# A change to a kernel

A Trainium2 kernel in Tile. Each change is traced through the code before it is run; then its result is given, and at the end why.

## The reference

~~~python
import math
import jax, jax.numpy as jnp
from jax import lax
import numpy as np
D_MODEL = 1024
BATCH = 1
SEQ = 512
DEPTH = 1
N_HEADS = 8
HEAD_DIM = 64
V_DIM = 2 * HEAD_DIM
QK_WIDTH = N_HEADS * 2 * HEAD_DIM
ATTN_WIDTH = N_HEADS * V_DIM
LRU_WIDTH = D_MODEL
LRU_BLOCKS = 8
LRU_BLOCK = LRU_WIDTH // LRU_BLOCKS
CONV_WIDTH = 4
LRU_C = 8.0
D_FF = 4 * D_MODEL
N_BUCKETS = 32
MAX_DISTANCE = 128
Q_BLOCK = 128
EPS = 1e-6
IN_WIDTH = 3 * QK_WIDTH // 2 * 0 + QK_WIDTH + QK_WIDTH + ATTN_WIDTH + 2 * LRU_WIDTH + 2 * D_MODEL
kernel_name = 'hybrid_diffattn_rglru_gated_block'
def rmsnorm(x, g):
    x32 = x.astype(jnp.float32)
    y = x32 * lax.rsqrt(jnp.mean(jnp.square(x32), axis=-1, keepdims=True) + EPS)
    return (y * g.astype(jnp.float32)).astype(x.dtype)
def rel_bucket(n):
    max_exact = N_BUCKETS // 2
    n = jnp.maximum(n, 0)
    nf = jnp.maximum(n, 1).astype(jnp.float32)
    large = max_exact + (jnp.log(nf / max_exact) / math.log(MAX_DISTANCE / max_exact)
                         * (N_BUCKETS - max_exact)).astype(jnp.int32)
    large = jnp.minimum(large, N_BUCKETS - 1)
    return jnp.where(n < max_exact, n, large)
def diff_attention(q, k, v, q_g, k_g, rel_bias, lam, subln_g, lambda_init):
    B, S = q.shape[0], q.shape[1]
    q = rmsnorm(q, q_g)
    k = rmsnorm(k, k_g)
    nb = S // Q_BLOCK
    qb = jnp.transpose(q.reshape(B, nb, Q_BLOCK, N_HEADS, 2, HEAD_DIM), (1, 0, 2, 3, 4, 5))
    k_pos = jnp.arange(S, dtype=jnp.int32)
    scale = HEAD_DIM ** -0.5
    bias_tab = rel_bias.astype(jnp.float32)
    def one_block(args):
        q_blk, blk = args
        q_pos = blk * Q_BLOCK + jnp.arange(Q_BLOCK, dtype=jnp.int32)
        rel = q_pos[:, None] - k_pos[None, :]
        bias = jnp.transpose(bias_tab[rel_bucket(rel)], (2, 0, 1))
        logits = jnp.einsum('bqhcd,bkhcd->bhcqk', q_blk, k).astype(jnp.float32) * scale
        logits = logits + bias[None, :, None]
        logits = jnp.where(rel >= 0, logits, -jnp.inf)
        p = jax.nn.softmax(logits, axis=-1)
        attn = p[:, :, 0] - lam * p[:, :, 1]
        return jnp.einsum('bhqk,bkhe->bqhe', attn.astype(v.dtype), v)
    out = lax.map(one_block, (qb, jnp.arange(nb, dtype=jnp.int32)))
    out = jnp.transpose(out, (1, 0, 2, 3, 4)).reshape(B, S, N_HEADS, V_DIM)
    out = rmsnorm(out, subln_g) * (1.0 - lambda_init)
    return out.reshape(B, S, ATTN_WIDTH)
def rg_lru_branch(xr, gr, conv_w, conv_b, w_a, b_a, w_x, b_x, lru_lambda):
    B, S, W = xr.shape
    gate = jax.nn.gelu(gr)
    xpad = jnp.pad(xr, ((0, 0), (CONV_WIDTH - 1, 0), (0, 0)))
    xc = conv_b
    for tap in range(CONV_WIDTH):
        xc = xc + xpad[:, tap:tap + S] * conv_w[tap]
    xblk = xc.reshape(B, S, LRU_BLOCKS, LRU_BLOCK)
    r = jax.nn.sigmoid(jnp.einsum('bsne,nef->bsnf', xblk, w_a) + b_a).reshape(B, S, W)
    i = jax.nn.sigmoid(jnp.einsum('bsne,nef->bsnf', xblk, w_x) + b_x).reshape(B, S, W)
    log_a = -LRU_C * r.astype(jnp.float32) * jax.nn.softplus(-lru_lambda.astype(jnp.float32))
    a = jnp.exp(log_a)
    mult = jnp.sqrt(-jnp.expm1(2.0 * log_a))
    b = mult * (i * xc).astype(jnp.float32)
    def combine(c1, c2):
        a1, b1 = c1
        a2, b2 = c2
        return a1 * a2, a2 * b1 + b2
    _, h = lax.associative_scan(combine, (a, b), axis=1)
    return (h.astype(xr.dtype)) * gate
def setup_inputs(seed: int = 0) -> dict:
    key = jax.random.key(seed)
    ks = jax.random.split(key, 24)
    f32 = jnp.float32
    nrm = lambda k, shape, scale: jax.random.normal(k, shape, f32) * scale
    gain = lambda k, shape: 1.0 + 0.05 * jax.random.normal(k, shape, f32)
    x = jax.random.normal(ks[0], (BATCH, SEQ, D_MODEL), f32)
    u = jax.random.uniform(ks[15], (DEPTH, LRU_WIDTH), f32, minval=0.9, maxval=0.999)
    a0 = u ** (1.0 / LRU_C)
    lru_lambda = jnp.log(a0) - jnp.log1p(-a0)
    return {
        'x': x,
        'norm_mix_g': gain(ks[1], (DEPTH, D_MODEL)),
        'w_in': nrm(ks[2], (DEPTH, D_MODEL, IN_WIDTH), D_MODEL ** -0.5),
        'q_norm_g': gain(ks[3], (DEPTH, HEAD_DIM)),
        'k_norm_g': gain(ks[4], (DEPTH, HEAD_DIM)),
        'lambda_q1': nrm(ks[5], (DEPTH, HEAD_DIM), 0.1),
        'lambda_k1': nrm(ks[6], (DEPTH, HEAD_DIM), 0.1),
        'lambda_q2': nrm(ks[7], (DEPTH, HEAD_DIM), 0.1),
        'lambda_k2': nrm(ks[8], (DEPTH, HEAD_DIM), 0.1),
        'subln_g': gain(ks[9], (DEPTH, V_DIM)),
        'conv_w': nrm(ks[10], (DEPTH, CONV_WIDTH, LRU_WIDTH), CONV_WIDTH ** -0.5),
        'conv_b': nrm(ks[11], (DEPTH, LRU_WIDTH), 0.02),
        'w_rg_a': nrm(ks[12], (DEPTH, LRU_BLOCKS, LRU_BLOCK, LRU_BLOCK), LRU_BLOCK ** -0.5),
        'b_rg_a': nrm(ks[13], (DEPTH, LRU_BLOCKS, LRU_BLOCK), 0.02),
        'w_rg_x': nrm(ks[14], (DEPTH, LRU_BLOCKS, LRU_BLOCK, LRU_BLOCK), LRU_BLOCK ** -0.5),
        'b_rg_x': nrm(ks[16], (DEPTH, LRU_BLOCKS, LRU_BLOCK), 0.02),
        'lru_lambda': lru_lambda,
        'w_proj_attn': nrm(ks[17], (DEPTH, ATTN_WIDTH, D_MODEL), ATTN_WIDTH ** -0.5),
        'w_proj_rnn': nrm(ks[18], (DEPTH, LRU_WIDTH, D_MODEL), LRU_WIDTH ** -0.5),
        'w_out': nrm(ks[19], (DEPTH, D_MODEL, D_MODEL), D_MODEL ** -0.5),
        'norm_mlp_g': gain(ks[20], (DEPTH, D_MODEL)),
        'w_up': nrm(ks[21], (DEPTH, D_MODEL, D_FF), D_MODEL ** -0.5),
        'w_down': nrm(ks[22], (DEPTH, D_FF, D_MODEL), D_FF ** -0.5),
        'rel_bias': nrm(ks[23], (N_BUCKETS, N_HEADS), 0.5),
    }
def reference(x, norm_mix_g, w_in, q_norm_g, k_norm_g, lambda_q1, lambda_k1, lambda_q2, lambda_k2,
              subln_g, conv_w, conv_b, w_rg_a, b_rg_a, w_rg_x, b_rg_x, lru_lambda,
              w_proj_attn, w_proj_rnn, w_out, norm_mlp_g, w_up, w_down, rel_bias):
    B, S, _ = x.shape
    offs = np.cumsum([QK_WIDTH, QK_WIDTH, ATTN_WIDTH, LRU_WIDTH, LRU_WIDTH, D_MODEL]).tolist()
    for l in range(DEPTH):
        lambda_init = 0.8 - 0.6 * math.exp(-0.3 * l)
        h = rmsnorm(x, norm_mix_g[l])
        proj = jnp.einsum('bsd,de->bse', h, w_in[l])
        q, k, v, xr, gr, g_attn, g_rnn = jnp.split(proj, offs, axis=-1)
        q = q.reshape(B, S, N_HEADS, 2, HEAD_DIM)
        k = k.reshape(B, S, N_HEADS, 2, HEAD_DIM)
        v = v.reshape(B, S, N_HEADS, V_DIM)
        lam = (jnp.exp(jnp.sum(lambda_q1[l].astype(jnp.float32) * lambda_k1[l].astype(jnp.float32)))
               - jnp.exp(jnp.sum(lambda_q2[l].astype(jnp.float32) * lambda_k2[l].astype(jnp.float32)))
               + lambda_init)
        attn_out = diff_attention(q, k, v, q_norm_g[l], k_norm_g[l], rel_bias, lam, subln_g[l], lambda_init)
        rnn_out = rg_lru_branch(xr, gr, conv_w[l], conv_b[l], w_rg_a[l], b_rg_a[l],
                                w_rg_x[l], b_rg_x[l], lru_lambda[l])
        y_attn = jnp.einsum('bse,ed->bsd', attn_out, w_proj_attn[l])
        y_rnn = jnp.einsum('bse,ed->bsd', rnn_out, w_proj_rnn[l])
        merged = jax.nn.sigmoid(g_attn) * y_attn + jax.nn.sigmoid(g_rnn) * y_rnn
        x = x + jnp.einsum('bsd,de->bse', merged, w_out[l])
        h2 = rmsnorm(x, norm_mlp_g[l])
        up = jnp.square(jax.nn.relu(jnp.einsum('bsd,df->bsf', h2, w_up[l])))
        x = x + jnp.einsum('bsf,fd->bsd', up, w_down[l])
    return x
_drawn_inputs = setup_inputs
def setup_inputs(seed=0):
    import zlib
    import numpy as np
    out = dict(_drawn_inputs(seed))
    spreads = {}
    factors = {'k_norm_g': 2.701, 'lambda_q1': 64.0, 'lambda_k2': 3.396, 'b_rg_a': 64.0, 'b_rg_x': 39.255}
    for name, (base, spread) in spreads.items():
        noise = np.random.default_rng([zlib.crc32(name.encode()), seed]).standard_normal(out[name].shape)
        drawn = base * np.exp(spread * noise) if base else spread * noise
        out[name] = __import__('jax').numpy.asarray(drawn.astype(out[name].dtype))
    for name, factor in factors.items():
        out[name] = (out[name] * factor).astype(out[name].dtype)
    return out
~~~

## The kernel

This version passes the check below. Parts that the changes do not touch are left out, as marked.

~~~python
# ... lines 1 to 4 stand in the diff
import concourse.tile as tile
from concourse import mybir
from concourse.masks import make_identity
from concourse._compat import with_exitstack
F32 = mybir.dt.float32
F32R = mybir.dt.float32r
I32 = mybir.dt.int32
AF = mybir.ActivationFunctionType
ALU = mybir.AluOpType
AX = mybir.AxisListType
ORDER = mybir.DependencyInfo(mybir.DependencyClass.NoSync, mybir.DependencyReason.DATA)
P = 128
S = 512
DM = 1024
NT = S // P
KT = DM // P
NH = 8
DFF = 4096
EPS = 1e-6
# ... lines 24 to 30 left out
def tile_block(ctx: ExitStack, tc: tile.TileContext, x, w_in, w_rga, w_rgx, w_pa, w_pr, w_o,
# ... lines 32 to 35 left out
    wp = ctx.enter_context(tc.tile_pool(name="wp", bufs=3))
    hp = ctx.enter_context(tc.tile_pool(name="hp", bufs=1))
    sm = ctx.enter_context(tc.tile_pool(name="sm", bufs=4))
# ... lines 39 to 44 left out
    nb = {"acc": 3, "at": 5}
    last = {}
    class InOrder:
        def __init__(self, engine):
            self.engine = engine
        def __getattr__(self, op):
            f = getattr(self.engine, op)
            def go(*a, **k):
                ins = f(*a, **k)
                i = ins.ins if hasattr(ins, "ins") else ins
                if self.engine in last:
                    tc.add_manual_dep(i, last[self.engine], ORDER, reason="order")
                last[self.engine] = i.name
                return ins
            return go
    V, A, G, T = InOrder(nc.vector), InOrder(nc.scalar), InOrder(nc.gpsimd), nc.tensor
    def psum(tag):
        return pp.tile([P, 512], F32, tag=tag, name=tag, bufs=nb[tag])
# ... lines 63 to 66 left out
    class Weights:
        def __init__(self, ahead, raws):
            self.reqs, self.raw, self.units, self.shift = [], [], [], []
# ... lines 70 to 75 left out
        def fetch(self):
            while len(self.raw) < min(len(self.reqs), len(self.units) + self.raws):
                src, a = self.reqs[len(self.raw)]
                raw = wp.tile([P, a, 1024 // a], F32, tag="wraw", name="wraw", bufs=2)
                nc.sync.dma_start(raw, src.rearrange("p (k c) -> p k c", k=a))
                self.raw.append(raw)
        def cast(self, late=None):
            assert slots[0] > 0
# ... lines 84 to 86 left out
            raw, a = self.raw[n], self.reqs[n][1]
            hi, lo = weight_pair(self.shift[n])
            A.copy(hi, raw)
            self.units.append((hi, lo))
            def rest():
                V.tensor_tensor(out=lo, in0=raw, in1=hi.bitcast(F32), op=ALU.subtract)
                self.raw[n] = None
                self.fetch()
            if late is None:
                rest()
# ... lines 97 to 101 left out
        def get(self):
            if len(self.units) == self.pos:
                self.cast()
            self.pos += 1
            return self.units[self.pos - 1]
        def free(self):
# ... lines 108 to 112 left out
    def split(hi, lo, src, scale=None):
# ... lines 114 to 119 left out
    def cols_proj(ws, acts, done, by_col=False, nu=2):
        kn = 4 * nu
        going.append(1)
        if by_col:
            us, ps = [ws.get() for _ in range(nu)], []
# ... lines 125 to 140 left out
        ps = [psum("acc"), psum("acc")]
# ... lines 142 to 160 left out
    def fill_in(filler, amount):
        owed[0] += amount
        while owed[0] > 0:
            got = next(filler, None)
# ... lines 165 to 179 left out
        V.tensor_scalar(out=t, in0=ss, scalar1=1.0 / n, scalar2=EPS, op0=ALU.mult, op1=ALU.add)
# ... lines 181 to 184 left out
            self.b = hp.tile([P, 2 * S + 48], F32R, tag="tail", name="tail")[:, :2 * S].rearrange("p (k s) -> p k s", s=S)
# ... lines 186 to 208 left out
    OQ, OK_, OV, OX, OG, OGA, OGR = (j * DM for j in range(7))
# ... lines 210 to 233 left out
    summed = [{p: dp.tile([P, 1024], F32, name=f"up{n}{p}") for p in ("M5", "M7", "M6", "M4")} for n in range(2, 8, 2)]
    def weight_sums(behind):
        t = stg.tile([P, 1024], F32, name="sum")
# ... lines 237 to 249 left out
    def gate_out(dst, j, ps, rb=None):
        u = unit("gate", F32)
        for c in range(2):
            src = ps[c]
            if rb is not None:
                src = u[:, c, :]
# ... lines 256 to 258 left out
    with tc.tile_pool(name="p1", bufs=1) as p1:
# ... lines 260 to 265 left out
        ssq = p1.tile([P, S], F32, name="ssq")
# ... lines 267 to 286 left out
        ps = [[psum("at"), psum("at")] for z in range(2)]
# ... lines 288 to 301 left out
        def two(k, zs=(0, 1)):
            for z in zs:
                for c in range(2):
                    w = ws[z][k // 4]
                    cs = slice(c * P, (c + 1) * P)
                    mm3(ps[z][c], (w[0][:, k % 4, cs], w[1][:, k % 4, cs]), (hu[0][:, k, :], hu[1][:, k, :]), k == 0, k == KT - 1)
# ... lines 308 to 315 left out
        late = []
# ... lines 317 to 340 left out
    V.tensor_scalar(out=qg, in0=smt[:, C_QG:C_QG + 1], scalar1=0.125, scalar2=None, op0=ALU.mult)
    kg = smt[:, C_KG:C_KG + 1]
    sg = cp.tile([P, 1], F32, name="sg")
    V.tensor_scalar(out=sg, in0=smt[:, C_SG:C_SG + 1], scalar1=1.0 - LAMBDA_INIT, scalar2=None, op0=ALU.mult)
    hb = cp.tile([P, 16], F32, name="hb")
    V.tensor_scalar(out=hb, in0=smt[:, C_BA:C_BA + 16], scalar1=0.5, scalar2=None, op0=ALU.mult)
# ... lines 347 to 352 left out
    wk = es_at.enter_context(tc.tile_pool(name="wk", bufs=1, reuse_waits="tile"))
    t2 = {n: wk.tile([P, 2], F32, name=n) for n in ("ls", "le")}
# ... lines 355 to 358 left out
    def toep_in(h):
        toep[h] = wk.tile([P, S], F32, tag="toep", name="toep", bufs=2)
        t0 = trep[h][0:1, :]
# ... lines 362 to 374 left out
    def bias_table():
# ... lines 376 to 386 left out
        for (c0, n), o in zip(parts, ohs):
            ps = psum("at")
# ... lines 389 to 402 left out
        V.tensor_tensor(out=pv, in0=lv[:, :, 0, :], in1=lv[:, :, 1, :], op=ALU.mult)
        ls, le = t2["ls"], t2["le"]
        V.tensor_reduce(out=ls, in_=pv, axis=AX.X, op=ALU.add)
        A.activation(le, ls, AF.Exp)
        V.scalar_tensor_tensor(out=lneg, in0=le[:, 1:2], scalar=-LAMBDA_INIT, in1=le[:, 0:1], op0=ALU.add, op1=ALU.subtract)
    def softplus():
        lam = smt[:, C_LM:C_LM + KT]
        ab, e, den, s, s2, po, tmp, mx = t8
        V.tensor_scalar(out=mx, in0=lam, scalar1=-1.0, scalar2=0.0, op0=ALU.mult, op1=ALU.max)
        V.memset(po, 1.0 / 17.0)
        A.activation(ab, lam, AF.Abs)
        A.activation(e, ab, AF.Exp, scale=-1.0)
        yield
        V.tensor_scalar(out=den, in0=e, scalar1=2.0, scalar2=None, op0=ALU.add)
# ... lines 417 to 419 left out
        V.tensor_tensor(out=s, in0=e, in1=tmp, op=ALU.mult)
        yield
        V.tensor_tensor(out=s2, in0=s, in1=s, op=ALU.mult)
# ... lines 423 to 428 left out
        V.tensor_tensor(out=tmp, in0=po, in1=s, op=ALU.mult)
        yield
        V.scalar_tensor_tensor(out=den, in0=tmp, scalar=2.0, in1=mx, op0=ALU.mult, op1=ALU.add)
        yield
        V.tensor_scalar(out=sp[:, 0, :], in0=den, scalar1=-4.0, scalar2=None, op0=ALU.mult)
        V.tensor_scalar(out=sp[:, 1, :], in0=den, scalar1=2.0, scalar2=None, op0=ALU.mult)
        yield
    def qkv_pair(j, qk, v):
# ... lines 437 to 455 left out
        def turn(qi, qn, gsc, hh):
            ps = psum("at")
# ... lines 458 to 479 left out
        banks = {o: [] for o in (OQ, OK_, OV)}
        qn = {o: [] for o in (OQ, OK_)}
        pend, half = [], []
        for o, qi, gsc in ((OK_, 1, kg), (OQ, 0, qg), (OV, None, None)):
            for t, cost in enumerate(proj(o, banks[o])):
                half.append(None)
                ready = half.pop(0) if len(half) > 2 else None
# ... lines 487 to 506 left out
    def attention(fills, qks, vs, pads):
# ... lines 508 to 537 left out
        def soft_b(s):
# ... lines 539 to 543 left out
            r2 = sm.tile([P, 1], F32, tag="r2", name="r2")
# ... lines 545 to 547 left out
        def turn(s):
# ... lines 549 to 580 left out
        def post_b(h):
            of, sq = st["of", h]
            ps = psum("at")
# ... lines 584 to 604 left out
        def at(step, f, *a):
# ... lines 606 to 642 left out
    def rnn_chunk(j, rp):
# ... lines 644 to 653 left out
        def conv(px):
# ... lines 655 to 667 left out
            def tail():
# ... lines 669 to 688 left out
        def gates(cs):
            for c in cs:
                t = 2 * j + c
                th = []
                for z in range(2):
                    ps = psum("at")
# ... lines 695 to 746 left out
    def y_rnn(mh):
        act = lambda k: (R[k][:, 0, :], R[k][:, 1, :])
        firsts = []
        for j in range(4):
# ... lines 751 to 762 left out
            if j == 1:
                ps = [[psum("acc"), psum("acc")] for _ in firsts]
# ... lines 765 to 792 left out
    with tc.tile_pool(name="rp", bufs=1, reuse_waits="tile") as rp:
# ... lines 794 to 796 left out
        def tick(cost):
# ... lines 798 to 802 left out
            while side and spare[0] > 0:
                spare[0] -= 1
                side.pop(0)()
# ... lines 806 to 808 left out
        for j in range(4):
            conv, gelu, gates, lru = rnn_chunk(j, rp)
            for n, cost in enumerate(cols_proj(wb, h_act, keep.append)):
                if pend and n == 2:
                    pend[0]((0,))
                if pend and n == 4:
                    pend[0]((1,))
                    side.extend(pend[1]())
                    pend = None
                tick(cost)
            side[:0] = conv(keep.pop())
            for cost in cols_proj(wb, h_act, keep.append):
                tick(cost)
            side.extend(gelu(keep.pop()))
# ... lines 823 to 827 left out
        side.extend(pend[1]())
        wa.ahead = 2
        while side:
# ... lines 831 to 837 left out
    nb = {"acc": 8}
    fin = ctx.enter_context(tc.tile_pool(name="fin", bufs=1, reuse_waits="tile"))
# ... lines 840 to 842 left out
    x2 = fin.tile([P, KT, S], F32, name="x2")
    for k in range(0, KT, 2):
        nc.sync.dma_start(x2[:, k:k + 2, :], x[:, k * S:(k + 2) * S].rearrange("p (k s) -> p k s", s=S))
    r2 = fin.tile([P, S], F32, name="r2")
    scratch = fin.tile([P, 4, S], F32, tag="us1", name="scratch")
    V.tensor_copy(onesr, ones)
    ssq = scratch[:, 1, :]
    owing, late = [], []
    def hi_part(dst, src):
        A.copy(dst[:, 0], src)
    def lo_part(dst, src):
        V.tensor_tensor(out=dst[:, 1], in0=src, in1=dst[:, 0].bitcast(F32), op=ALU.subtract)
    def sums_to(fs, a21, a11, a22, a12):
        for m, (x, y, op) in enumerate(((a21, a22, ALU.subtract), (fs[:, 0], a11, ALU.subtract), (a11, a21, ALU.subtract), (a12, fs[:, 1], ALU.add))):
            V.tensor_tensor(out=fs[:, m], in0=x, in1=y, op=op)
    def merged(j):
        def done(ps):
            q = [fin.tile([P, 2, 256], F32, tag=f"q{j % 2 * 2 + c}", name="q") for c in range(2)]
            d = h2[:, :, j]
            for c in range(2):
                t = 2 * j + c
                V.tensor_tensor(out=x2[:, t, :], in0=ps[c], in1=x2[:, t, :], op=ALU.add)
                A.activation(q[c], x2[:, t, :].rearrange("p (u s) -> p u s", u=2), AF.Copy, scale=smt[:, C_G2 + t:C_G2 + t + 1])
# ... lines 866 to 868 left out
            def sums():
                fs = fin.tile([P, 4, 256], F32, tag="fs", name="fs")
                sums_to(fs, *(q[m // 2][:, m % 2] for m in (1, 0, 3, 2)))
                if j == 3:
                    late.append(lambda: hi_part(d[:, :, 4:8], fs))
                else:
                    hi_part(d[:, :, 4:8], fs)
                late.append(lambda: lo_part(d[:, :, 4:8], fs))
            def squares():
                for c in range(2):
                    t = 2 * j + c
                    sq = ssq if t == 0 else scratch[:, 2 + t % 2, :]
                    A.activation(sq, x2[:, t, :], AF.Square)
                    if t:
                        late.append(lambda sq=sq: V.tensor_tensor(out=ssq, in0=ssq, in1=sq, op=ALU.add))
            owing.extend((squares, sums) if j == 3 else (sums, squares))
        return cols_proj(wb, lambda k: mT[k], done)
    FORM = {"M1": 0, "M4": 1, "M2": 2, "M5": 3, "M6": 4, "M7": 5, "M3": 6}
    ACT8 = {"M1": 0, "M4": 3, "M2": 2, "M5": 4, "M6": 5, "M7": 6, "M3": 7}
    BANK = {"M2": "X", "M5": "Z", "M3": "Z"}
    ORDER7 = ("M1", "M5", "M6", "M2", "M7", "M3", "M4")
    every = (0, 1, 2, 3)
    steps = []
    def products(kind, a, order=ORDER7):
        steps.extend((kind, a, p, every) for p in order)
    for d in range(4):
        if d:
            products("up", 2 * d)
# ... lines 897 to 904 stand in the diff
    number = {o: n for n, o in enumerate(ops)}
    class Task:
        def __init__(self, engine, us, go, after, land):
# ... lines 908 to 915 stand in the diff
        return t
    def join(t, *after):
        for x in after:
# ... lines 919 to 925 stand in the diff
    places = ["wp"] * 4 + ["fin"]
    def load_task(what, src):
        def go(tag):
            t = (wp if tag == "wraw" else fin).tile([P, 4, 256], F32, tag=tag, name="raw", bufs=len(buffers[tag]))
            nc.sync.dma_start(t, src.rearrange("p (k c) -> p k c", k=4))
            raw[what] = t
        t = task("SP", 0.1, go, (), LOAD)
        t.raw = what
        users[what] = [t]
        return t
    def cast_task(o, what, after):
        n = number[o]
        def go():
            place = places[n % len(places)]
# ... lines 940 to 953 stand in the diff
    def weight_tasks(kind, a):
        def unit(p, what, *after):
            o = kind, a, p
            casts[o] = cast_task(o, what, after)
            lows[o] = low_task(o, what, (casts[o],))
# ... lines 959 to 965 stand in the diff
            users[y].append(t)
            return t
        if kind == "pl":
            for p in ("b0", "b2", "b1", "b3"):
                unit(p, (kind, a, p), load_task((kind, a, p), w_up[a, int(p[1])]))
        elif kind == "up":
            for p in ORDER7:
                b = {"M1": 0, "M2": 2, "M3": 3}.get(p)
                unit(p, (kind, a, p), load_task((kind, a, p), summed[a // 2 - 1][p] if b is None else w_up[a, b]))
        else:
            b = w_dn[2 * a[0] + a[1]].rearrange("a b p c -> (a b) p c") if kind == "dn" else w_up[a]
            w = [(kind, a, f"b{q}") for q in range(4)]
            l = [load_task(w[q], b[q]) for q in range(4)]
            m1 = unit("M1", w[0], l[0])
            s5 = grow("DVE", w[0], w[1], m1, l[1])
            m5 = unit("M5", w[0], s5)
            s7 = grow("POOL", w[1], w[3], s5, l[3])
            s6 = grow("DVE", w[0], w[3], m5, l[3])
            m6 = unit("M6", w[0], s6)
            s4 = grow("POOL", w[0], w[2], m6, l[2])
            unit("M2", w[2], l[2])
# ... lines 987 to 989 left out
    for kind, a in dict.fromkeys(s[:2] for s in steps):
        weight_tasks(kind, a)
    two = lambda b: b.rearrange("p (u s) -> p u s", u=2)
    one = lambda t: t.rearrange("p (m u) s -> p m u s", m=1)
    made = {}
    def begin(n):
        if forms[n] is None:
            if n % 2:
                t = fin.tile([P, 7168 + 64], F32R, tag="us1", name="us")[:, 48:48 + 7168]
            else:
                t = hp.tile([P, 7168], F32R, tag="hT", name="us")
# ... lines 1001 to 1003 left out
    def quarter(n, i):
        if (n, i) not in quads:
            quads[n, i] = fin.tile([P, 2, 256], F32, tag=q_tag(n, i), name="q")
        return quads[n, i]
    def rest(n, m):
        if (n, "r", m) not in quads:
            quads[n, "r", m] = (fin if m else hp).tile([P, 2, 2, 256], F32, tag="fs" if m else "tail", name="fs")
        return quads[n, "r", m]
    def hi_go(n, f0, f1, src):
        def go():
            begin(n)
            hi_part(forms[n][:, :, f0:f1], src())
        return go
    def lo_go(n, f0, f1, src):
        return lambda: lo_part(forms[n][:, :, f0:f1], src())
    def squared(q, src):
        A.activation(q, src, AF.Relu)
        A.activation(q, q, AF.Square)
    held = {}
    def first_use(tag, t):
        join(t, *held.get(tag, ()))
# ... lines 1025 to 1032 stand in the diff
            made[n, f] = h, l
        if n >= 2:
            join(h, last_of_chunk[n // 2 - 1])
        if n == 1:
            join(h, norm_split)
        return h, l
    def total_task(n, m, *after):
        def go():
            q = [quarter(n, i) for i in range(4)]
            fs = [rest(n, k) for k in range(m // 2 + 1)]
# ... lines 1043 to 1049 stand in the diff
        held.setdefault(tag, []).append(t)
        if m == 3:
            held["tail"].append(t)
        for i in ((0, 2), (1,), (1, 0), (3,))[m]:
            held[q_tag(n, i)].append(t)
        return t
    def totals(n, q0, q1, q2, q3):
# ... lines 1057 to 1075 stand in the diff
            return [t]
        i, f = {"M2": (1, 0), "M7": (2, 1), "M3": (3, 2)}[p]
        def go():
            q = quarter(n, i)
            if p == "M7":
# ... lines 1081 to 1088 stand in the diff
        return [t]
    def plain_posts(n, c, u, pe, state):
        out = []
# ... lines 1092 to 1098 stand in the diff
            if u == 1:
                join(t, state[i])
            state[i] = t
            out.append(t)
            if u == 1 and i:
                form_tasks(n, (0, 0, 1, 2)[i], (0, 1, 2, 3)[i], lambda i=i: one(quarter(n, i)), (t,), q_tag(n, i))
        if c == u == 1:
            totals(n, *(state[i] for i in range(4)))
        return out
    DOWN = {"M1": (0, 0, 1), "M2": (0, 0, 1), "M6": (1, 0, -1), "M5": (1, 1, 1), "M7": (1, 1, -1), "M3": (1, 0, 1), "M4": (0, 1, 1)}
    scale_tasks = {}
    def down_posts(a, p, pe, us):
        ch, m = a
        c, h, sign = DOWN[p]
        t0, s = 4 * m + 2 * c, slice(256 * h, 256 * h + 256)
        def place():
            return x2[:, t0 + us.start:t0 + us.stop, s]
        def go():
            ps = banks["dn", a, BANK.get(p, "Y")]
            b = ps[us.start][:, :256].rearrange("p (o s) -> p o s", o=1) if isinstance(ps, tuple) else two(ps)[:, us]
            o = place()
            if sign < 0:
                V.tensor_tensor(out=o, in0=o, in1=b, op=ALU.subtract)
# ... lines 1122 to 1128 stand in the diff
            def scaled():
# ... lines 1130 to 1136 stand in the diff
        return [t]
    done_at = {}
    s2 = hp.tile([P, 2, S], F32R, tag="tail", name="s2")
    I = InOrder(nc.tensor)
    ready = [lambda: casts[ops[0]].go()]
    for n in range(3):
        ready.append(lambda n=n: (lows[ops[n]].go(), casts[ops[n + 1]].go()))
    first = [t for t in plan if t.raw][:4]
    n_ready = [0]
    def load():
        while first and (len(first) > 2 or len(wb.raw) == len(wb.reqs)):
            t = first.pop(0)
            t.start = -20.0
            tag = ("ra", "rb", "wraw", "wraw")[3 - len(first)]
            buffers[tag].append(t.raw)
            del buffers[tag][0]
            t.go(tag)
    def ahead():
        load()
        if slots[0] > 0 and ops[n_ready[0]] in raw:
            slots[0] -= 1
            ready[n_ready[0]]()
            n_ready[0] += 1
    for j in range(4):
        if j == 2:
            wb.raws = 2
        for n, _ in enumerate(merged(j)):
            load()
            while late and n == 1:
                late.pop(0)()
            if j == 3 and n == 0:
                ahead()
                ahead()
            while owing and n == 0:
                owing.pop(0)()
    ahead()
    ahead()
    for n in range(n_ready[0]):
        casts[ops[n]].start = -20.0
        if n < n_ready[0] - 1:
            lows[ops[n]].start = -20.0
# ... lines 1178 to 1189 stand in the diff
    state = {}
    def bank_task(key, us, go, after, fresh):
        if fresh:
            seq.append(key)
            if len(seq) > 8:
                after = list(after) + queue[seq[-9]]
        else:
            after = list(after) + queue.get(key, [])
        return task("PE", us, go, after)
    def norm_go():
        ps = banks["norm"] = psum("acc")
        for z in range(2):
            I.matmul(ps, onesr.broadcast_to([P, P]), s2[:, z], start=z == 0, stop=z == 1)
    def product_go(o, pairs, u, fresh):
        kind, a, p = o
# ... lines 1205 to 1212 stand in the diff
            for v in range(u.start, u.stop):
                d = banks[b][v][:, :256] if split_y else banks[b][:, 256 * v:256 * v + 256]
                for z, i in enumerate(pairs):
                    for e, (l, r) in enumerate(((hi, 0), (hi, 1), (lo, 0))):
                        act = h2[:, r, i, ACT8[p]] if kind != "dn" else forms[2 * a[0] + i // 2][:, r, f, i % 2]
                        I.matmul(d, l[:, i, P * v:P * v + P], act, start=fresh and z == e == 0 and (v == 0 or split_y),
                                 stop=i == 3 and e == 2, skip_group_check=True)
        return go
    def plain_go(o, half):
        kind, a, p = o
        oc, kc = int(p[1]) % 2, int(p[1]) // 2
        def go():
            hi, lo = units[o]
            if kc == half == 0:
                for u in range(2):
                    banks[kind, a, oc, u] = psum("acc")
            for m in range(4 * half, 4 * half + 4):
                u, i = (m // 4, m % 4) if kc else (m % 2, m // 2)
                for e, (l, r) in enumerate(((hi, 0), (hi, 1), (lo, 0))):
                    I.matmul(banks[kind, a, oc, u], l[:, i, P * u:P * u + P], h2[:, r, i, 2 * kc:2 * kc + 2], start=kc == i == e == 0, stop=kc == 1 and i == 3 and e == 2)
        return go
    for kind, a, p, pairs in steps:
        o = kind, a, p
        if kind == "pl":
# ... lines 1237 to 1253 stand in the diff
            continue
        if (kind, a) not in state:
            state[kind, a] = {}
        b = kind, a, BANK.get(p, "Y")
        split_y = kind == "dn" and a[0] == 3 and b[2] == "Y"
        fresh = b not in queue
        after = [lows[o]]
        if kind == "dn":
            after += [x for i in pairs for x in made[2 * a[0] + i // 2, FORM[p]]]
        elif a == 1 and p in ("M5", "M6", "M7", "M3"):
            after.append(low3)
        end = 3 in pairs
        posts = []
# ... lines 1267 to 1272 stand in the diff
                posts += now
            else:
                queue[key] = []
        queue[b] = posts
        if end:
            free_at[o] = pe
        if kind == "dn" and a[1] == 1:
            last_of_chunk[a[0]] = pe
# ... lines 1281 to 1341 stand in the diff
    n = np.maximum(d, 0)
    nf = np.maximum(n, 1).astype(np.float32)
    large = 16 + (np.log(nf / np.float32(16)) / np.float32(math.log(8.0)) * np.float32(16)).astype(np.int32)
    b = np.where(n < 16, n, np.minimum(large, NBUCKET - 1))
    oh = np.zeros((64, TW), np.float32)
    for y in range(TW):
        oh[b[y] if d[y] >= 0 else NBUCKET, y] = 1.0
    return oh
def kernel(**inputs):
    import concourse.bacc as _bacc
    from concourse.bass_utils import run_bass_kernel_spmd as _run
    g = {k: np.asarray(v) for k, v in inputs.items()}
    pt = lambda a: a.reshape(-1, KT, P).transpose(2, 0, 1).reshape(P, -1)
    smalls = np.concatenate([
        pt(g["conv_w"][0]), pt(g["conv_b"]), pt(g["b_rg_a"].reshape(1, DM)), pt(g["b_rg_x"].reshape(1, DM)), pt(g["lru_lambda"]),
# ... lines 1357 to 1366 left out
    for name, a in ins.items():
# ... lines 1368 to 1370 left out
    args.append(nc.dram_tensor("out_0_dram", (DM, S), F32, kind="ExternalOutput").ap())
# ... lines 1372 to 1374 left out
    return r.results[0]["out_0_dram"].T.reshape(1, S, DM)
~~~

## The check

Each version is built for the chip and then run in the instruction-level simulator with its race detector on. The run must end, and the outputs must be finite and agree with the reference within bounds. A version can fail by a data race, a semaphore race, a deadlock, NaN or inf, wrong values, a read of memory that it has not written, or a refusal by the build. The simulator fills memory that was never written with NaN and refuses most reads of bytes that still belong to an earlier tile. Tile gives a tile its slot at its first write; tiles of one tag take their slots in the order in which the code first writes them, while other ready work may be reordered; a deadlock over slots is found when the kernel is built.

## Change 1, to the kernel above

~~~diff
--- before.py
+++ after.py
@@ -1,4 +1,6 @@
+import heapq
 import math
+import random
 from contextlib import ExitStack
 import numpy as np
 import concourse.bass as bass
@@ -897,8 +899,8 @@
         else:
             products("pl", 0, ("b0", "b2", "b1", "b3"))
         products("uq", 2 * d + 1)
-        products("dn", (d, 0), ("M1", "M2"))
-        steps.extend(("dn", (d, 0), p, q) for p, q in (("M5", (0, 1)), ("M6", every), ("M5", (2, 3))))
+        products("dn", (d, 0), ("M1",))
+        steps.extend(("dn", (d, 0), p, q) for q, ps in (((0, 1), ("M2", "M5", "M6")), ((2, 3), ("M6", "M2", "M5"))) for p in ps)
         products("dn", (d, 0), ("M7", "M3", "M4"))
         products("dn", (d, 1))
     ops = list(dict.fromkeys(s[:3] for s in steps))
@@ -908,8 +910,8 @@
             self.engine, self.us, self.go, self.after, self.land = engine, us, go, list(after), us + land
             self.then, self.start, self.due, self.raw, self.frees = [], None, None, None, []
     plan = []
-    def task(engine, us, go, after=(), land=0.0):
-        t = Task(engine, us, go, [x for x in after if x is not None], land)
+    def task(engine, us, go, after=(), land=None):
+        t = Task(engine, us, go, [x for x in after if x is not None], AFTER.get(engine, 0.0) if land is None else land)
         for x in t.after:
             x.then.append(t)
         plan.append(t)
@@ -919,7 +921,10 @@
             if x is not None and x not in t.after:
                 t.after.append(x)
                 x.then.append(t)
-    LOAD, SUM = 4.4, 4.9
+    LOAD, SUM, HOP, TRIES = 4.4, 4.9, 0.06, 400
+    AFTER = {"PE": 0.17, "DVE": 0.09, "ACT": 0.09}
+    dve = lambda columns: 0.08 + 0.00105 * columns
+    act = lambda columns: 0.1 + 0.00085 * columns
     raw, units, quads, forms, banks = {}, {}, {}, [None] * 8, {}
     users = {}
     buffers = {"ra": [None], "rb": [None], "wraw": [None, None]}
@@ -940,14 +945,14 @@
             own = place == "fin"
             units[o] = weight_pair((0 if own else 64) if o[0] != "pl" else 192 if own else 0, fin if own else None)
             A.copy(units[o][0], raw[what])
-        t = task("ACT", 1.05, go, after)
+        t = task("ACT", act(1024), go, after)
         users[what].append(t)
         return t
     def low_task(o, what, after):
         def go():
             hi, lo = units[o]
             V.tensor_tensor(out=lo, in0=raw[what], in1=hi.bitcast(F32), op=ALU.subtract)
-        t = task("DVE", 1.16, go, after)
+        t = task("DVE", dve(1024), go, after)
         users[what].append(t)
         return t
     casts, lows = {}, {}
@@ -959,7 +964,7 @@
             return lows[o]
         def grow(engine, x, y, *after):
             if engine == "DVE":
-                t = task("DVE", 1.16, lambda: V.tensor_tensor(out=raw[x], in0=raw[x], in1=raw[y], op=ALU.add), after)
+                t = task("DVE", dve(1024), lambda: V.tensor_tensor(out=raw[x], in0=raw[x], in1=raw[y], op=ALU.add), after)
             else:
                 t = task("POOL", 0.9, lambda: G.dma_start(raw[x], raw[y], accum_op=ALU.add), after, SUM)
             users[x].append(t)
@@ -1025,8 +1030,8 @@
         held[tag] = []
     def form_tasks(n, f0, f1, src, after, *tags):
         w = f1 - f0
-        h = task("ACT", 0.22 + 0.42 * w, hi_go(n, f0, f1, src), after)
-        l = task("DVE", 0.1 + 0.53 * w, lo_go(n, f0, f1, src), (h,))
+        h = task("ACT", act(512 * w), hi_go(n, f0, f1, src), after)
+        l = task("DVE", dve(512 * w), lo_go(n, f0, f1, src), (h,))
         for tag in tags:
             held.setdefault(tag, []).extend((h, l))
         for f in range(f0, f1):
@@ -1043,7 +1048,7 @@
             x, y, op = ((0, 2, ALU.subtract), (None, 1, ALU.subtract), (1, 0, ALU.subtract), (3, None, ALU.add))[m]
             f = fs[0][:, 0 if m == 1 else 1]
             V.tensor_tensor(out=fs[m // 2][:, m % 2], in0=f if x is None else q[x], in1=f if y is None else q[y], op=op)
-        t = task("DVE", 0.63, go, after)
+        t = task("DVE", dve(512), go, after)
         tag = "fs" if m >= 2 else "tail"
         if m % 2 == 0:
             first_use(tag, t)
@@ -1057,19 +1062,23 @@
         t0 = total_task(n, 0, q0, q2)
         t1 = total_task(n, 1, t0, q1)
         t2 = total_task(n, 2, q0, q1)
-        t3 = total_task(n, 3, t1, q3)
-        form_tasks(n, 3, 5, lambda: rest(n, 0), (t0, t1), "tail")
+        t3 = total_task(n, 3, t1, q3, t2)
+        if n % 2:
+            for f in (4, 3):
+                form_tasks(n, f, f + 1, lambda f=f: rest(n, 0)[:, f - 3:f - 2], (t1 if f == 4 else t0,), "tail")
+        else:
+            form_tasks(n, 3, 5, lambda: rest(n, 0), (t0, t1), "tail")
         form_tasks(n, 5, 7, lambda: rest(n, 1), (t2, t3), "fs")
     def up_posts(n, a, p, pe, state):
         bank = lambda: banks["uq" if n % 2 else "up", a, BANK.get(p, "Y")]
         if p in ("M1", "M5", "M6"):
             i = {"M1": 1, "M5": 2, "M6": 3}[p]
-            t = task("ACT", 0.62, lambda: A.copy(quarter(n, i), two(bank())), (pe,))
+            t = task("ACT", act(512), lambda: A.copy(quarter(n, i), two(bank())), (pe,))
             first_use(q_tag(n, i), t)
             state[i] = t
             return [t]
         if p == "M4":
-            t = task("ACT", 1.26, lambda: squared(quarter(n, 0), two(bank())), (pe,))
+            t = task("ACT", 0.1 + 2 * act(512), lambda: squared(quarter(n, 0), two(bank())), (pe,))
             first_use(q_tag(n, 0), t)
             held[q_tag(n, 0)].append(t)
             totals(n, t, state[1], state[2], state[3])
@@ -1081,8 +1090,8 @@
                 V.tensor_tensor(out=q, in0=q, in1=two(bank()), op=ALU.subtract)
             else:
                 V.tensor_tensor(out=q, in0=two(bank()), in1=q, op=ALU.add if p == "M2" else ALU.subtract)
-        t = task("DVE", 0.66, go, (pe, state[i]))
-        s = task("ACT", 1.26, lambda: squared(quarter(n, i), quarter(n, i)), (t,))
+        t = task("DVE", dve(512), go, (pe, state[i]))
+        s = task("ACT", 0.1 + 2 * act(512), lambda: squared(quarter(n, i), quarter(n, i)), (t,))
         held[q_tag(n, i)].append(s)
         state[i] = s
         form_tasks(n, f, f + 1, lambda: one(quarter(n, i)), (s,), q_tag(n, i))
@@ -1092,7 +1101,7 @@
         for i, b in zip(((1, 0), (3, 2))[c], range(2)):
             def go(i=i, b=b):
                 squared(quarter(n, i)[:, u], banks["pl", n, c, u][:, 256 * b:256 * b + 256])
-            t = task("ACT", 0.85, go, (pe,))
+            t = task("ACT", 0.1 + 2 * act(256), go, (pe,))
             if u == 0:
                 first_use(q_tag(n, i), t)
             held[q_tag(n, i)].append(t)
@@ -1122,7 +1131,7 @@
             else:
                 V.tensor_tensor(out=o, in0=b, in1=o, op=ALU.add)
         w = us.stop - us.start
-        t = task("DVE", 0.66 if w == 2 else 0.41, go, [pe] + [scale_tasks[x] for x in range(t0 + us.start, t0 + us.stop)] * (ch == 0))
+        t = task("DVE", dve(256 * w), go, [pe] + [scale_tasks[x] for x in range(t0 + us.start, t0 + us.stop)] * (ch == 0))
         for x in range(us.start, us.stop):
             done_at.setdefault((t0 + x, h), []).append(t)
         if ch == 3 and p in ("M2", "M7", "M3", "M4"):
@@ -1130,7 +1139,7 @@
                 o = place()
                 V.tensor_tensor(out=o, in0=o, in1=r2[:, s].rearrange("p (o s) -> p o s", o=1).broadcast_to([P, w, 256]), op=ALU.mult)
                 nc.sync.dma_start(out[(t0 + us.start) * P:(t0 + us.stop) * P, s].rearrange("(u p) s -> p u s", p=P), o)
-            k = task("DVE", 0.66 if w == 2 else 0.41, scaled, (turned,))
+            k = task("DVE", dve(256 * w), scaled, (turned,))
             for x in range(us.start, us.stop):
                 join(k, *done_at[t0 + x, h])
             k.land += 3.0
@@ -1178,12 +1187,12 @@
     owing.pop(0)()
     while late:
         late.pop(0)()
-    sum3 = task("DVE", 1.7, owing.pop(0))
-    high3 = task("ACT", 1.05, lambda: late.pop(0)(), (sum3,))
-    low3 = task("DVE", 1.16, lambda: late.pop(0)(), (high3,))
+    sum3 = task("DVE", 4 * dve(256), owing.pop(0))
+    high3 = task("ACT", act(1024), lambda: late.pop(0)(), (sum3,))
+    low3 = task("DVE", dve(1024), lambda: late.pop(0)(), (high3,))
     held["q2"], held["q3"], held["fs"] = [sum3], [sum3], [sum3, high3, low3]
-    norm_high = task("ACT", 0.62, lambda: A.copy(s2[:, 0], ssq))
-    norm_split = task("DVE", 0.63, lambda: V.tensor_tensor(out=s2[:, 1], in0=ssq, in1=s2[:, 0].bitcast(F32), op=ALU.subtract), (norm_high,))
+    norm_high = task("ACT", act(512), lambda: A.copy(s2[:, 0], ssq))
+    norm_split = task("DVE", dve(512), lambda: V.tensor_tensor(out=s2[:, 1], in0=ssq, in1=s2[:, 0].bitcast(F32), op=ALU.subtract), (norm_high,))
     turned = None
     last_of_chunk, pe, queue, seq = {}, None, {}, []
     free_at = {}
@@ -1205,8 +1214,8 @@
         b, f = (kind, a, BANK.get(p, "Y")), FORM[p]
         split_y = kind == "dn" and a[0] == 3 and b[2] == "Y"
         def go():
-            if b not in banks:
-                banks[b] = (psum("acc"), psum("acc")) if split_y else psum("acc")
+            if fresh:
+                banks[b] = (*banks.get(b, ()), psum("acc")) if split_y else psum("acc")
             hi, lo = units[o]
             if kind == "dn" and a[1] == 0 and p == "M1" and u.start == 0:
                 I.matmul((banks[b][0] if split_y else banks[b])[:, :64], hi[:, 0, :P], forms[2 * a[0]][:, 0, f, 0, :64], start=True, stop=True)
@@ -1237,17 +1246,19 @@
             oc, kc = int(p[1]) % 2, int(p[1]) // 2
             for half in range(2):
                 pe = task("PE", 2.73, plain_go(o, half), (pe, lows[o]))
+                pe.label = o
                 if kc == half == 0:
                     seq.extend((kind, a, oc, u) for u in range(2))
                 if kc:
                     queue[kind, a, oc, half] = plain_posts(a, oc, half, pe, state)
             if p == "b3":
                 pe = task("PE", 0.46, norm_go, (pe, norm_split))
+                pe.label = "norm"
                 seq.append("norm")
-                turn = task("DVE", 0.66, lambda: V.tensor_scalar(out=r2, in0=banks["norm"], scalar1=1.0 / DM, scalar2=EPS, op0=ALU.mult, op1=ALU.add), (pe,))
+                turn = task("DVE", dve(512), lambda: V.tensor_scalar(out=r2, in0=banks["norm"], scalar1=1.0 / DM, scalar2=EPS, op0=ALU.mult, op1=ALU.add), (pe,))
                 queue["norm"] = [turn]
                 for t in range(KT):
-                    scale_tasks[t] = task("DVE", 0.63, lambda t=t: V.tensor_tensor(out=x2[:, t, :], in0=x2[:, t, :], in1=r2, op=ALU.mult), (turn,))
+                    scale_tasks[t] = task("DVE", dve(512), lambda t=t: V.tensor_tensor(out=x2[:, t, :], in0=x2[:, t, :], in1=r2, op=ALU.mult), (turn,))
                 turned = task("DVE", 3.35, lambda: V.reciprocal(r2, r2), scale_tasks.values())
                 held["tail"] = [pe]
             free_at[o] = pe
@@ -1267,6 +1278,7 @@
         for u in (slice(0, 1), slice(1, 2)) if split_y else (slice(0, 2),):
             key = (*b, u.start) if split_y else b
             pe = bank_task(key, 2.73 * len(pairs) / 4 * (u.stop - u.start) / 2, product_go(o, pairs, u, fresh), [pe, *after], fresh)
+            pe.label = (o, pairs, u.start)
             if split_y or end:
                 now = down_posts(a, p, pe, u) if kind == "dn" else up_posts(a, a, p, pe, state[kind, a])
                 queue[key] = now
@@ -1281,61 +1293,104 @@
     for n, o in enumerate(ops):
         if n >= len(places):
             join(casts[o], free_at[ops[n - len(places)]])
-    HOP = 0.15
-    left = {t: len(t.then) for t in plan}
+        if n:
+            join(casts[o], casts[ops[n - 1]])
     clk = 0.0
     for t in plan:
         if t.engine == "PE":
-            t.due = clk
+            t.ideal = clk
             clk += t.us
-    todo = [t for t in plan if not t.then]
-    while todo:
-        t = todo.pop()
-        late_start = min([x.due - t.land - (HOP if x.engine != t.engine else 0.0) for x in t.then], default=2e3)
-        t.due = late_start if t.due is None else min(t.due, late_start)
-        for x in t.after:
-            left[x] -= 1
-            if not left[x]:
-                todo.append(x)
-    assert all(t.due is not None for t in plan)
-    free = {"PE": 0.0, "DVE": 3.0, "ACT": 3.0, "POOL": 0.0, "SP": 0.0}
     began = [t for t in plan if t.start is not None]
-    wait = [t for t in plan if t.start is None]
-    end_of = lambda t: t.start + t.land
-    busy_raw = lambda what: what is not None and any(x.start is None or end_of(x) > now for x in users[what])
-    now = 0.0
-    while wait:
-        for e in free:
-            if free[e] > now + 1e-9:
-                continue
-            best = None
-            for t in wait:
-                if t.engine != e or best is not None and best.due <= t.due:
+    begun = {t: t.start for t in began}
+    first_held = {g: list(h) for g, h in buffers.items()}
+    def hop(x, t):
+        return HOP if x.engine != t.engine else x.us - x.land if x.engine == "PE" else 0.0
+    def set_due():
+        left = {t: len(t.then) for t in plan}
+        for t in plan:
+            t.due = t.ideal if t.engine == "PE" else 2e3
+        todo = [t for t in plan if not t.then]
+        while todo:
+            t = todo.pop()
+            for x in t.after:
+                x.due = min(x.due, t.due - x.land - hop(x, t))
+                left[x] -= 1
+                if not left[x]:
+                    todo.append(x)
+    def lay_out(rank):
+        for t in plan:
+            t.start = begun.get(t)
+        held_by = {g: list(h) for g, h in first_held.items()}
+        free = {"PE": 0.0, "DVE": 3.0, "ACT": 3.0, "POOL": 0.0, "SP": 0.0}
+        left = {t: sum(x.start is None for x in t.after) for t in plan}
+        coming, ready = [], {e: [] for e in free}
+        tags = {}
+        open_users = {w: sum(x.start is None for x in u) for w, u in users.items()}
+        raw_free = {}
+        def comes(t):
+            heapq.heappush(coming, (max([x.start + x.land + hop(x, t) for x in t.after], default=0.0), t.id))
+        for t in plan:
+            if t.start is None and not left[t]:
+                comes(t)
+        now = 0.0
+        todo = len(plan) - len(began)
+        while todo:
+            while coming and coming[0][0] <= now + 1e-9:
+                t = plan[heapq.heappop(coming)[1]]
+                heapq.heappush(ready[t.engine], (rank[t.id], t.id))
+            for e in free:
+                if free[e] > now + 1e-9 or not ready[e]:
                     continue
-                if any(x.start is None or end_of(x) + (HOP if x.engine != e else 0.0) > now + 1e-9 for x in t.after):
-                    continue
-                if t.raw and all(busy_raw(h[0]) for h in buffers.values()):
-                    continue
-                best = t
-            if best is not None:
-                best.start = now
-                free[e] = now + best.us
-                wait.remove(best)
-                if best.raw:
-                    tag = min((g for g, h in buffers.items() if not busy_raw(h[0])), key=lambda g: max((end_of(x) for x in users.get(buffers[g][0], ())), default=-30.0))
-                    buffers[tag].append(best.raw)
-                    del buffers[tag][0]
-                    best.go = lambda go=best.go, tag=tag: go(tag)
-        times = [v for v in free.values() if v > now + 1e-9]
-        times += [x for t in plan if t.start is not None for x in (end_of(t), end_of(t) + HOP) if x > now + 1e-9]
-        if wait:
-            now = min(times)
+                t = plan[ready[e][0][1]]
+                if t.raw:
+                    can = [g for g, h in held_by.items() if h[0] is None or not open_users[h[0]] and raw_free.get(h[0], -1.0) <= now + 1e-9]
+                    if not can:
+                        continue
+                    tags[t] = min(can, key=lambda g: raw_free.get(held_by[g][0], -1.0))
+                    held_by[tags[t]] = held_by[tags[t]][1:] + [t.raw]
+                heapq.heappop(ready[e])
+                t.start = now
+                free[e] = now + t.us
+                todo -= 1
+                for w in t.uses:
+                    open_users[w] -= 1
+                    raw_free[w] = max(raw_free.get(w, -1.0), t.start + t.land)
+                for x in t.then:
+                    left[x] -= 1
+                    if not left[x]:
+                        comes(x)
+            times = [v for e, v in free.items() if v > now + 1e-9]
+            times += [coming[0][0]] if coming else []
+            times += [v for v in raw_free.values() if v > now + 1e-9] if ready["SP"] else []
+            now = min([v for v in times if v > now + 1e-9], default=1e4)
+            if now > 1e3:
+                return now, None
+        return max(t.start + t.us for t in plan if t.engine == "PE"), tags
+    for n, t in enumerate(plan):
+        t.id = n
+        t.uses = [w for w, u in users.items() if t in u]
+    set_due()
+    rank = [t.due for t in plan]
+    best, tags = lay_out(rank)
+    rng = random.Random(1)
+    import time; t0=time.time(); print("first", best)
+    for n in range(TRIES):
+        at = rng.uniform(-20.0, best)
+        other = [r + (rng.gauss(0.0, 2.0) if t.engine != "PE" and at < t.due < at + 30.0 else 0.0) for r, t in zip(rank, plan)]
+        got = lay_out(other)[0]
+        if got <= best:
+            best, rank = got, other
+    print("time", time.time()-t0)
+    best, tags = lay_out(rank)
+    print("model PE end", best, "ideal", clk, {e: sum(t.us for t in plan if t.engine == e) for e in ("DVE", "ACT", "POOL")})
     pes = [t for t in plan if t.engine == "PE"]
-    print("model PE end", pes[-1].start + pes[-1].us, "ideal", sum(t.us for t in pes), {e: sum(t.us for t in plan if t.engine == e) for e in free})
     for x, t in zip(pes, pes[1:]):
-        if t.start - x.start - x.us > 0.2: print("stall at", round(t.start, 1), round(t.start - x.start - x.us, 2), pes.index(t), [(y.engine, round(end_of(y), 2)) for y in t.after if end_of(y) > t.start - 0.3])
-    for t in sorted((t for t in plan if t not in began), key=lambda t: t.start):
-        t.go()
+        if t.start - x.start - x.us > 0.2: print("stall at", t.label, round(t.start, 1), round(t.start - x.start - x.us, 2), pes.index(t), [(y.engine, round(y.start + y.land, 2)) for y in t.after if y.start + y.land > t.start - 0.3])
+    for t in sorted((t for t in plan if t not in begun), key=lambda t: t.start):
+        if t in tags:
+            t.go(tags[t])
+        else:
+            t.go()
     es_ps.close()
 def _onehot():
     d = 511 - np.arange(TW)
~~~

### Trace

1. The hunks, in order.
 - Imports: `heapq` and `random` are added.
 - `steps`: for each `("dn", (d, 0))`, `M1` stays whole. Then `M2, M5, M6` run with pairs `(0, 1)` and `M6, M2, M5` with `(2, 3)`. Banks are X, Z and Y.
 - `task`: the default of `land` becomes `AFTER.get(engine, 0.0)`.
 - Constants: `TRIES`, `AFTER`, `dve`, `act` are added, `HOP` goes from 0.15 to 0.06, and the time estimates of many tasks change.
 - `totals`: `t3` also waits on `t2`. For odd `n`, forms 4 and 3 become separate tasks reading `rest(n, 0)`, tag "tail".
 - `product_go`: `banks[b]` is made on `fresh`; a split Y bank becomes a tuple grown one tile at a time.
 - Labels on PE tasks; casts chained in order.
 - The list scheduler becomes `set_due`, `lay_out` and a random search over ranks. Prints are added.

2. Imports and names. `act` in `tile_block` is shadowed by a local `act =` in the inner `go` of `product_go` and by another in `y_rnn`, so neither is disturbed. `t0=time.time()` binds a name that `totals` and `down_posts` hold as their own locals. `AFTER` is a closure name assigned before the first `load_task` call. Nothing fails here.

3. Does the new step order change `ops`, and with it the weight slots? `dict.fromkeys(s[:3] ...)` gives M1, M2, M5, M6, M7, M3, M4 for (d, 0), as the old list did. A cast at position n joins `free_at[ops[n - len(places)]]`, and for these `dn` products `free_at[o] = pe` is set only under `end`, where `end = 3 in pairs`. M2, M5 and M6 are therefore released at their `(2, 3)` steps. At most four units among M1, M2, M5, M6 are wanted before that, against five places. The chain `join(casts[o], casts[ops[n - 1]])` follows the same order. This closes.

4. Are the PSUM groups of the non-split chunks (a[0] = 0, 1, 2) still sound when they interleave? X, Z and Y are three separate `psum("acc")` tiles. The Trainium skill's PSUM page says that a start clears the written-bits of one bank's zero region, and that a later matmul without it adds where the bit is set.
 - M2 with (0, 1): `fresh` is true, so `start` occurs at z = e = v = 0. The v = 1 columns then find clear bits and overwrite.
 - M2 with (2, 3): b is in `queue`, so `fresh` is false and the products add.
 - M6 with (0, 1): `after` takes `queue[Y]`, the posts of M1, so M1's sum is read before M6 adds. With `end` false, `queue[key] = []` and no post is made. M6 with (2, 3) has `end` true and posts once.
 Chunks 0 to 2 therefore get each post exactly once.

5. The tuple growth for chunk 3. `split_y = kind == "dn" and a[0] == 3 and b[2] == "Y"`. For M1 of (3, 0), `fresh` is computed once, before the loop over u, so it is true for both halves. The u = 0 go makes `banks[b] = (p0,)`; the u = 1 go makes `(p0, p1)`. The post of u = 0 reads `ps[us.start]`, index 0, and depends on that PE task; the post of u = 1 reads index 1. The 64-column matmul runs only for `u.start == 0` and uses `banks[b][0]`. `seq` gets the two keys in the same order as the two `psum` calls, so the eight-slot rotation holds.

6. Now the posts of chunk 3 with M6 cut in two. M6 has bank Y, since `BANK` names only M2, M5 and M3. So `split_y` is true for M6 of (3, 0). The deciding line is unchanged: `if split_y or end:` then `now = down_posts(a, p, pe, u)`. Under the old steps M6 ran with `every`, so `end` was true whenever split_y was, and each u was posted once.
 Under the new steps:
 - pairs (0, 1), u = 0: `end` is false, `split_y` is true, and a post is made;
 - pairs (0, 1), u = 1: another post;
 - pairs (2, 3), u = 0 and u = 1: two more.
 M6 is thus posted four times instead of two.

7. Could `down_posts` ignore the partial call? Its arguments are `a, p, pe, us`; pairs are not passed. `DOWN["M6"]` is `(1, 0, -1)`, so c = 1, h = 0, t0 = 4*0 + 2 = 2. The go executes `V.tensor_tensor(out=o, in0=o, in1=b, op=ALU.subtract)` whenever it runs. On the first call, x2 tile 2 (u = 0) or 3 (u = 1), columns 0:256, loses M1 plus the (0, 1) half of M6. On the second it loses M1 plus all of M6. Only the second belongs to the result, so an extra M1 + half M6 stays subtracted. The later M7, M3 and M4 posts carry no term that would cancel it: each adds or subtracts its bank once.

8. Is the double post perhaps a race instead? The second M6 task has `after` equal to `queue[key]`, the first post, so PE accumulates after the DVE read. The two posts are on one engine through `InOrder`, and both read and write x2, dependencies that the framework tracks. It is ordered, hence deterministic and finite.

9. Does the faulty region reach the output? `done_at` for tiles 2 and 3, h = 0 holds the posts, and `scaled` for ch = 3 multiplies by `r2` and stores `out` rows 256 to 511, columns 0:256. `scaled` for that place follows M3, whose `DOWN` is `(1, 0, 1)`. One eighth of the output carries an extra term of the size of one of four chunks' Winograd products, not a rounding effect.

10. The split "tail" forms. For odd n, f = 4 reads `rest(n, 0)[:, 1:2]` after t1, and f = 3 reads `[:, 0:1]` after t0. Those are the columns that `total_task` writes for m = 1 and m = 0. `form_tasks` records each reader in `held["tail"]`, and t3, which reads `fs[0][:, 1]`, is appended there too. The `fs` tile is opened by t2 (m = 2), and t3 now follows it. No unwritten read appears.

11. The scheduler. Emission is sorted by `t.start`, and each task starts no earlier than its predecessors' end. `hop` for PE to PE gives us - land = -0.17, so a successor comes at start + us, still after its predecessor. Loads pick a tag only if the oldest holder's users have all started and landed, so the tile order of each tag follows the emission. A rank that blocks returns `1e4, None` and is rejected by `got <= best`, unless the first layout blocks too. Whether it does cannot be settled without simulating the list, but the policy starts from due times much as before.

12. Forecast. The double M6 post in chunk 3 is certain on every schedule and yields finite wrong values. The only competing fault is a blocked first layout, which is merely possible. The version should build, run to the end and miss the reference in out rows 256 to 511, sequence columns 0 to 255.

Verdict before the run: it gives wrong values (chance of passing: 4 in 100).

### Result

The version gave wrong values.

~~~text
output 0 (1, 512, 1024): relative error 1.876e-01 (under 2e-2 is asked for); farthest at (0, 120, 432): -2.10471773147583 for 2.2252416610717773
~~~

## Trying a fix

Step 6 found it: `if split_y or end:` posts chunk 3's `M6` after pairs `(0, 1)` too. Row 120, column 432 of the message lies in step 9's tile 3, inside sequence columns 0 to 255. Error 1.876e-01 fits the extra subtraction. Posting only under `end` keeps the new order.

~~~diff
--- before.py
+++ after.py
@@ -1280,5 +1280,5 @@
             pe = bank_task(key, 2.73 * len(pairs) / 4 * (u.stop - u.start) / 2, product_go(o, pairs, u, fresh), [pe, *after], fresh)
             pe.label = (o, pairs, u.start)
-            if split_y or end:
+            if end:
                 now = down_posts(a, p, pe, u) if kind == "dn" else up_posts(a, a, p, pe, state[kind, a])
                 queue[key] = now
~~~

Each `M6` half bank is now read once, after pairs `(2, 3)`; the first half still waits for the `M1` post, and `queue[key] = []` leaves the second to PE order, as in chunks 0 to 2. All other split products have `end` true. Two DVE tasks fewer shift the random search, so another emission order may appear; a second hidden numeric fault is the smaller risk. Chance of passing: 90 in 100.

The patched version passed the check.

The pass confirms that posting only under `end` removes the surplus subtraction; the patched version was not run on a chip. The patch cures the fault and gives up nothing of the change: the split order, the growing tuple and the rank search stay. Wherever `split_y` held together with `end`, the posts are as before. The run did not test the other hunks alone, so it does not prove them one by one.

## Why change 1 failed

The deciding rule comes from the code: `down_posts` folds a whole bank into `x2`, so it may run once for each product and half, after that product's last pair. Before the change M6 ran with `every`, so `split_y` never held without `end`.

A chip would compute the same wrong sums (not run), since the extra instructions are in the program and are ordered.

The trace in hindsight. The forecast was right. Steps 6, 7 and 9 decided it, and they hold. The result settles step 11's open doubt only as far as it matters: the build and the run ended, so the layout finally chosen did not block. Whether the first layout blocked is not shown, since a later rank could have replaced it. The patched version also passed with its two posts fewer. No deciding step rested on left-out lines; step 11 left the schedule itself unsimulated.

To carry over. When a step list is changed so that a product is issued in parts, check every condition that fires the product's read-out: a clause such as `split_y or end` that was safe for whole products may add an unfinished accumulation to the result as well as the finished one.
